# A change to a kernel

A Trainium2 kernel in Tile for eight cores. Each change is traced through the code before it is run; then its result is given, and at the end why.

## The inputs

From the reference program:

~~~python
D_MODEL = 1024
BATCH = 1
SEQ = 256
DEPTH = 1
GRID_W = 64
CTX_LEN = 256
HGRN_HEADS = 4
HGRN_DK = 128
HGRN_DV = 128
HGRN_W = HGRN_HEADS * HGRN_DK
GLA_HEADS = 4
GLA_DK = 64
GLA_DV = 128
GLA_WK = GLA_HEADS * GLA_DK
GLA_WV = GLA_HEADS * GLA_DV
GLA_GATE_RANK = 16
GLA_GATE_NORMALIZER = 16.0
CHUNK = 64
IN_SIZES = (HGRN_W, HGRN_W, HGRN_W, HGRN_W, HGRN_W,
            GLA_WK, GLA_WK, GLA_WV, GLA_GATE_RANK, GLA_GATE_RANK, GLA_WV,
            D_MODEL, D_MODEL)
IN_DIM = sum(IN_SIZES)
N_EXPERTS = 32
TOP_K = 4
D_EXPERT = 1024
SWIGLU_LIMIT = 7.0
SWIGLU_ALPHA = 1.702
MOE_BLOCK = 256
NORM_EPS = 1e-6
kernel_name = "hybrid_hgrn2_gla_moe_prefix_dit"
_drawn_inputs = setup_float32
def setup_float32(seed: int = 0) -> dict:
    key = jax.random.key(0)
    ks = jax.random.split(key, 27)
    nrm = lambda k, shape, s: jax.random.normal(k, shape, jnp.float32) * s
    gain = lambda k, shape: 1.0 + 0.02 * jax.random.normal(k, shape, jnp.float32)
    D, E, F = D_MODEL, N_EXPERTS, D_EXPERT
    return {
        "x": nrm(ks[0], (BATCH, SEQ, D), 1.0),
        "c": nrm(ks[1], (BATCH, D), 1.0),
        "ctx": nrm(ks[2], (BATCH, CTX_LEN, D), 1.0),
        "c_ctx": nrm(ks[3], (D,), 1.0),
        "w_ada": nrm(ks[4], (DEPTH, D, 6 * D), 0.5 * D ** -0.5),
        "b_ada": nrm(ks[5], (DEPTH, 6 * D), 0.01),
        "g_pre_mix": gain(ks[6], (DEPTH, D)),
        "g_post_mix": gain(ks[7], (DEPTH, D)),
        "g_pre_ffn": gain(ks[8], (DEPTH, D)),
        "g_post_ffn": gain(ks[9], (DEPTH, D)),
        "w_in": nrm(ks[10], (DEPTH, D, IN_DIM), D ** -0.5),
        "hgrn_lb": nrm(ks[11], (DEPTH + 1, 2, HGRN_W), 0.1),
        "hgrn_norm_w": gain(ks[12], (DEPTH, HGRN_DV)),
        "gla_gk_w2": nrm(ks[13], (DEPTH, 2, GLA_GATE_RANK, GLA_WK), GLA_GATE_RANK ** -0.5),
        "gla_gk_b": nrm(ks[14], (DEPTH, 2, GLA_WK), 0.1),
        "gla_norm_w": gain(ks[15], (DEPTH, GLA_DV)),
        "w_up_a": nrm(ks[16], (DEPTH, HGRN_W, D), HGRN_W ** -0.5),
        "w_up_b": nrm(ks[17], (DEPTH, GLA_WV, D), GLA_WV ** -0.5),
        "w_o": nrm(ks[18], (DEPTH, D, D), D ** -0.5),
        "w_router": nrm(ks[19], (DEPTH, D, E), D ** -0.5),
        "b_router": nrm(ks[20], (DEPTH, E), 0.01),
        "w_gate": nrm(ks[21], (DEPTH, E, D, F), D ** -0.5),
        "b_gate": nrm(ks[22], (DEPTH, E, F), 0.01),
        "w_up": nrm(ks[23], (DEPTH, E, D, F), D ** -0.5),
        "b_up": nrm(ks[24], (DEPTH, E, F), 0.01),
        "w_down": nrm(ks[25], (DEPTH, E, F, D), F ** -0.5),
        "b_down": nrm(ks[26], (DEPTH, E, D), 0.01),
    }
def setup_float32(seed=0):
    import zlib
    import numpy as np
    out = dict(_drawn_inputs(seed))
    spreads = {}
    factors = {'g_post_mix': 4.354,
     'g_post_ffn': 8.0,
     'hgrn_norm_w': 7.767,
     'gla_norm_w': 4.674,
     'b_router': 2.9,
     'b_gate': 8.0,
     'b_up': 8.0,
     'b_down': 8.0}
    for name, (base, spread) in spreads.items():
        noise = np.random.default_rng([zlib.crc32(name.encode()), seed]).standard_normal(out[name].shape)
        drawn = base * np.exp(spread * noise) if base else spread * noise
        out[name] = __import__('jax').numpy.asarray(drawn.astype(out[name].dtype))
    for name, factor in factors.items():
        out[name] = (out[name] * factor).astype(out[name].dtype)
    return out
def setup_inputs():
    return {k: jnp.asarray(v).astype(jnp.bfloat16) for k, v in setup_float32(0).items()}
~~~

## The kernel

This version passes the check below.

~~~python
import numpy as np
import concourse.bass as bass
import concourse.tile as tile
from concourse import mybir
F32 = mybir.dt.float32
F16 = mybir.dt.float16
BF = mybir.dt.bfloat16
U16 = mybir.dt.uint16
I32 = mybir.dt.int32
AF = mybir.ActivationFunctionType
OP = mybir.AluOpType
AX = mybir.AxisListType
P = 128
EPS = 1e-6
CAP = 128
GROUPS = [list(range(8))]
def input_shard_spec():
    k = ("core_a", "core_b", "hbm")
    e = (None, k, None, None)
    b = (None, k, None)
    return {
        "w_gate": e, "w_up": e, "w_down": e, "b_gate": b, "b_up": b, "b_down": b,
        "w_up_a": (None, None, k), "w_up_b": (None, None, k), "w_o": b,
    }
def _consts():
    p = np.arange(P)[:, None]
    q = np.arange(P)[None, :]
    f32 = [np.eye(P)]
    f32.append(((p // 64 == q // 64) & (p % 16 == q % 16)) * 1.0)
    f32 += [np.where(p < 64, 1.0, -1.0), np.where(p < 64, -1.0, 1.0), np.where(p < 64, 0.0, -1.0), np.where(p < 64, 1.0, 0.0)]
    f16 = [np.eye(P), (p < q) * 1.0, np.broadcast_to(q - 1000.0, (P, P))]
    for ql in range(2):
        f16.append((np.arange(32)[None, :] == ql * 16 + p % 16) * 1.0)
    f16.append(np.concatenate([np.repeat(np.eye(4), P, axis=1), np.zeros((P - 4, 4 * P))]))
    same = p // 64 == q // 64
    msk = [same & (p <= q)] * 4 + [same & (p >= q)] * 4
    cat = lambda l, d: np.ascontiguousarray(np.concatenate(l, axis=1).astype(d))
    return cat(f32, np.float32), cat(f16, np.float16), cat([m * 1 for m in msk], np.uint16)
class Arena:
    def __init__(self, pool, base, end):
        self.pool, self.at, self.end = pool, base, end
    def __call__(self, name, shape, dt, at=None):
        n = int(np.prod(shape[1:])) * SZ[dt]
        n = (n + 31) // 32 * 32
        if at is None:
            at = self.at
            self.at += n
        assert at + n <= self.end, (name, at, n, self.end)
        return self.pool.tile(shape, dt, name=name, tag=name, offset=at)
SZ = {F32: 4, F16: 2, BF: 2, U16: 2, I32: 4}
def kernel(tc, ins, outs):
    nc = tc.nc
    V, A, T, G, S = nc.vector, nc.scalar, nc.tensor, nc.gpsimd, nc.sync
    out = outs[0]
    t32, t16, tmk = _consts()
    ctab, ctab16, ctabm = nc.inline_tensor(t32, name="ctab"), nc.inline_tensor(t16, name="ctab16"), nc.inline_tensor(tmk, name="ctabm")
    SYNC = mybir.DependencyInfo(mybir.DependencyClass.Sync, mybir.DependencyReason.DATA)
    with tc.sbuf_pool(name="sb", bufs=1) as sb, tc.psum_pool(name="ps", bufs=1) as pp, tc.manual_schedule():
        SLOT = 16384
        NS = 10
        XB = NS * SLOT + 11 * 1024 + 512
        hi = Arena(sb, NS * SLOT, XB)
        xa = Arena(sb, XB, 212800)
        lo = Arena(sb, 5 * SLOT, 8 * SLOT)
        lo2 = Arena(sb, 8 * SLOT, NS * SLOT)
        pcount = [0]
        def ps(shape, dt, bank, name=None):
            pcount[0] += 1
            nm = name or f"ps{pcount[0]}"
            return pp.tile(shape, dt, name=nm, tag=nm, offset=bank * 2048)
        def after(ins_, dep):
            tc.add_manual_dep(ins_.ins, dep.ins.name, SYNC, reason="order")
        cc, blocks = [None], []
        def open_(outs_, n):
            blocks.append(tc.collective(replica_groups=GROUPS, shared_outs=[o[:] for o in outs_], sems=n))
            cc[0] = blocks[-1].__enter__()
        def close():
            blocks.pop().__exit__(None, None, None)
        ctb = hi("ctb", [P, 260], F32)
        idf, blk = ctb[:, 0:128], ctb[:, 128:256]
        s_, ns_, nb_, fm_ = (ctb[:, 256 + k : 257 + k] for k in range(4))
        cth = hi("cth", [P, 960], F16)
        idh, tri, iot = cth[:, 0:128], cth[:, 128:256], cth[:, 256:384]
        selR = [cth[:, 384 + 32 * k : 416 + 32 * k] for k in range(2)]
        sel4 = cth[0:4, 448:960].rearrange("p (e n) -> p e n", e=4)
        ones = hi("ones", [P, P], F32)
        oneh = hi("oneh", [P, P], F16)
        idb = hi("idb", [P, P], BF)
        epst = hi("epst", [P, 1], F32)
        vc = lo("vc", [16, P], BF)
        v1 = lo("v1", [56, P], BF)
        v2 = lo("v2", [P, P], BF)
        xt = lo("xt", [P, 4, 1024], BF)
        wada1 = lo("wada1", [P, 8, 256], BF)
        SCR = lo.at
        scr = lo("scr", [P, 1024], BF)
        scr2 = lo("scr2", [P, 1024], BF)
        dg = lo("dg", [P, 2, 4, P], F16)
        ma1 = hi("ma1", [P, 8, 4], F32)
        open_([ma1], 1)
        A.preload_act_table_set("natural_log_exp_and_others")
        pids = S.partition_id()
        pidg = G.partition_id()
        A.dma_start(out=vc[0:8, :], in_=ins["c"][0].rearrange("(k p) -> k p", p=P))
        A.dma_start(out=vc[8:16, :], in_=ins["c_ctx"].rearrange("(k p) -> k p", p=P))
        A.dma_start(out=ctb[:], in_=ctab[:, :])
        wav = ins["w_ada"][0].rearrange("(k p) f -> p k f", p=P)
        S.dma_start(out=wada1[:], in_=wav[:, :, bass.ds(pids * 256, 256)])
        A.dma_start(out=xt[:, 0:2, :], in_=ins["ctx"][0].rearrange("(t p) d -> p t d", p=P))
        S.dma_start(out=v1[8:56, :], in_=ins["b_ada"][0].rearrange("(k p) -> k p", p=P))
        S.dma_start(out=v1[0:8, :], in_=ins["g_pre_mix"][0].rearrange("(k p) -> k p", p=P))
        A.dma_start(out=xt[:, 2:4, :], in_=ins["x"][0].rearrange("(t p) d -> p t d", p=P))
        V.memset(epst[:], EPS)
        V.memset(v2[:], 0.0)
        wiv = ins["w_in"][0].rearrange("(k p) f -> p k f", p=P)
        def pair(dst, lo_, width, reg, n):
            return [S.dma_start(out=dst(d), in_=wiv[:, :, bass.ds(reg + (lo_ + d * width), n)]) for d in range(2)]
        wz = lo("wz", [P, 8, 2, 64], BF)
        wr = lo("wr", [P, 8, 32], BF)
        w2 = lo("w2", [32, P], BF)
        wg = lo("wg", [P, 8, 2, P], BF)
        wq = lo("wq", [P, 8, P], BF)
        wv = lo("wv", [P, 8, 2, 128], BF)
        wog = lo("wog", [P, 8, P], BF)
        wmg = lo("wmg", [P, 8, 2, 128], BF)
        wada2 = lo("wada2", [P, 8, 512], BF)
        G.memset(w2[:], 0.0)
        G.memset(wg[:], 0.0)
        V.memset(ones[:], 1.0)
        V.memset(oneh[:], 1.0)
        G.dma_start(out=w2[0:16, 0:32], in_=ins["gla_gk_w2"][0, 0][:, bass.ds(pidg * 32, 32)])
        G.dma_start(out=w2[16:32, 64:96], in_=ins["gla_gk_w2"][0, 1][:, bass.ds(pidg * 32, 32)])
        G.dma_start(out=v2[32:34, :].rearrange("l (d c) -> l d c", d=2), in_=ins["hgrn_lb"][:, :, bass.ds(pidg * 64, 64)])
        G.dma_start(
            out=v2[34:35, :].rearrange("l (d c) -> l d c", d=2)[:, :, 0:32],
            in_=ins["gla_gk_b"][0:1, :, bass.ds(pidg * 32, 32)],
        )
        HF = lo2.at
        hf = lo2("hf", [P, 8, 256], F32)
        hT = lo2("hT", [P, 8, 512], F16)
        hL = lo2("hL", [P, 8, 256], F16)
        V.tensor_copy(idb[:], idf)
        pc_ = ps([P, 16], BF, 0)
        T.transpose(pc_[:], vc[:], idb[0:16, 0:16])
        ce = hi("ce", [P, 16], F32)
        cf = hi("cf", [P, 16], F32)
        cT = hi("cT", [P, 2, 2, 8], F16)
        A.activation(ce[:], pc_[:], AF.Exp, scale=-1.0)
        V.tensor_scalar(ce[:], ce[:], 1.0, None, OP.add)
        V.reciprocal(ce[:], ce[:])
        V.tensor_tensor(cf[:], pc_[:], ce[:], OP.mult)
        V.tensor_copy(cT[:, 0].rearrange("p a k -> p (a k)"), cf[:])
        V.tensor_tensor(cT[:, 1].rearrange("p a k -> p (a k)"), cf[:], cT[:, 0].rearrange("p a k -> p (a k)"), OP.subtract)
        pm1 = ps([P, 2, 2, 2], F32, 1)
        for j in range(2):
            for k in range(8):
                T.matmul(pm1[:, j].rearrange("p h a -> p (h a)"), lhsT=wada1[:, k, j * 128 : (j + 1) * 128], rhs=cT[:, :, :, k].rearrange("p h a -> p (h a)"), start=k == 0, stop=k == 7)
        md1 = hi("md1", [P, 2, 2], F32)
        V.tensor_copy(md1[:], pm1[:, :, 0])
        V.tensor_tensor(md1[:], md1[:], pm1[:, :, 1], OP.add)
        def send(i, dst, src, **kw):
            return cc[0].remote_dma_broadcast_einops(kw.pop("view", dst), src, remote_sem=cc[0].sems[i], **kw)
        def recv(i, dst, inc):
            cc[0].wait_inc(cc[0].sems[i], inc, acquire=[dst])
        inc = send(0, ma1[:], md1[:].rearrange("p a b -> p (a b)"), repeat="R p f -> S p R f")
        trig1 = cc[0].last_trigger
        recv(0, ma1[:], inc)
        close()
        hp = pids // 2
        sp_ = pids % 2
        hpg = pidg // 2
        v1b = lo("v1b", [26, P], BF)
        mk = xa("mk", [P, 2, 4, P], U16)
        late = [S.dma_start(out=wr[:], in_=wiv[:, :, 3584:3616])]
        late += pair(lambda d: wz[:, :, d, :], 512, 512, pids * 64, 64)
        late += pair(lambda d: wv[:, :, d, :], 1536, 1536, hp * 128, 128)
        late += pair(lambda d: wg[:, :, d, 0:32], 2560, 256, pids * 32, 32)
        late += [S.dma_start(out=wq[:, :, 0:64], in_=wiv[:, :, bass.ds(pids * 64, 64)])]
        late += [S.dma_start(out=wada2[:], in_=wav[:, :, bass.ds(pids * 512 + 2048, 512)])]
        late += [S.dma_start(out=wog[:], in_=wiv[:, :, bass.ds(hp * 128 + sp_ * (3616 - 2048) + 2048, 128)])]
        late += pair(lambda d: wmg[:, :, d, :], 4128, 1024, pids * 128, 128)
        for d in late[:3]:
            after(d, trig1)
        G.dma_start(out=cth[:], in_=ctab16[:, :])
        G.dma_start(out=mk[:], in_=ctabm[:, :].rearrange("p (d c i) -> p d c i", d=2, c=4))
        for r, nm in ((0, "g_post_mix"), (8, "g_pre_ffn"), (16, "g_post_ffn")):
            G.dma_start(out=v1b[r : r + 8, :], in_=ins[nm][0].rearrange("(k p) -> k p", p=P))
        G.dma_start(out=v1b[24:25, :], in_=ins["hgrn_norm_w"][:, :])
        G.dma_start(out=v1b[25:26, :], in_=ins["gla_norm_w"][:, :])
        slots = []
        loads = []
        def load(e, m, at, paced=True):
            w = sb.tile([P, 8, 1024], BF, name=f"ew{len(slots)}", tag=f"ew{len(slots)}", offset=at)
            src = ins[("w_gate", "w_up", "w_down")[m]][0, e].rearrange("(k p) f -> p k f", p=P)
            for q in range(8):
                d = S.dma_start(out=w[:, q : q + 1, :], in_=src[:, q : q + 1, :])
                if paced:
                    after(d, loads[-4] if len(loads) >= 4 else late[8 + len(loads)])
                    loads.append(d)
            slots.append(w)
            return w
        xw = Arena(sb, 212800 - 7168, 212800)
        wup = xw("wup", [P, 8, 128], BF)
        wo = xw("wo", [P, 1024], BF)
        S.dma_start(out=wup[:, 0:4, :], in_=ins["w_up_a"][0].rearrange("(k p) f -> p k f", p=P))
        S.dma_start(out=wup[:, 4:8, :], in_=ins["w_up_b"][0].rearrange("(k p) f -> p k f", p=P))
        S.dma_start(out=wo[:], in_=ins["w_o"][0])
        xs = xw("xs", [P, 256], BF)
        for b in range(2):
            for q in range(4):
                S.dma_start(out=xs[b * 64 + q * 16 : b * 64 + q * 16 + 16, :], in_=ins["x"][0, bass.ds(pids * 16 + 128 * b, 16), q * 256 : q * 256 + 256])
        wrt = xw("wrt", [P, 8, 32], BF)
        S.dma_start(out=wrt[:], in_=ins["w_router"][0].rearrange("(k p) e -> p k e", p=P))
        brt = xw("brt", [32, 32], BF)
        S.dma_start(out=brt[:], in_=ins["b_router"][0:1, :].broadcast_to([32, 32]))
        ws = [load(i // 3, i % 3, i * SLOT) for i in range(5)]
        wrf = xw("wrf", [P, 8, 32], F32)
        ssq = hi("ssq", [P, 4], F32)
        rst = hi("rst", [P, 4], F32)
        for t in range(4):
            if t % 2 == 0:
                A.activation(scr[:], xt[:, t, :], AF.Square, accum_out=ssq[:, t : t + 1])
            else:
                V.scalar_tensor_tensor(scr2[:], xt[:, t, :], 1.0, xt[:, t, :], OP.mult, OP.mult, accum_out=ssq[:, t : t + 1])
        A.activation(rst[:], ssq[:], AF.Ln, scale=1.0 / 1024, bias=epst[:])
        A.activation(rst[:], rst[:], AF.Exp, scale=-0.5)
        for t in range(4):
            V.tensor_scalar(dg[:, 0, t, :], idf, rst[:, t : t + 1], None, OP.mult)
        for t in range(4):
            V.scalar_tensor_tensor(dg[:, 1, t, :], idf, rst[:, t : t + 1], dg[:, 0, t, :], OP.mult, OP.subtract)
        pv1 = ps([P, 56], BF, 2)
        T.transpose(pv1[:], v1[:], idb[0:56, 0:56])
        vec1 = hi("vec1", [P, 56], F32)
        V.tensor_copy(vec1[:], pv1[:])
        bada = vec1[:, 8:56]
        pv2 = ps([P, P], BF, 3)
        T.transpose(pv2[:], v2[:], idb[:])
        vec2 = hi("vec2", [P, 3], F32)
        V.tensor_copy(vec2[:], pv2[:, 32:35])
        ab = hi("ab", [P, 2, 2, 8], F32)
        t1 = hi("t1", [P, 2, 8], F32)
        mav = ma1[:].rearrange("p r (j w) -> p w (r j)", j=2)
        V.tensor_tensor(ab[:, 1], mav[:, :, 0:8], bada[:, 0:8].unsqueeze(1).broadcast_to([P, 2, 8]), OP.add)
        V.tensor_tensor(t1[:], mav[:, :, 8:16], bada[:, 8:16].unsqueeze(1).broadcast_to([P, 2, 8]), OP.add)
        V.scalar_tensor_tensor(ab[:, 0], t1[:], 1.0, vec1[:, 0:8].unsqueeze(1).broadcast_to([P, 2, 8]), OP.add, OP.mult)
        G.tensor_copy(wg[:, :, :, 64:96], wg[:, :, :, 0:32])
        G.tensor_copy(wq[:, :, 64:128], wq[:, :, 0:64])
        for k in range(8):
            pt = ps([P, 512], F32, (k + 4) % 8)
            for t in (2, 3, 0, 1):
                for l_ in range(2):
                    T.matmul(pt[:, t * 128 : (t + 1) * 128], lhsT=xt[:, t, k * 128 : (k + 1) * 128], rhs=dg[:, l_, t, :], start=l_ == 0, stop=l_ == 1)
            A.activation(hf[:, k, :], pt[:, 256:512], AF.Identity, scale=ab[:, 0, 0, k : k + 1], bias=ab[:, 1, 0, k : k + 1])
            V.tensor_scalar(hT[:, k, 0:256], pt[:, 0:256], ab[:, 0, 1, k : k + 1], ab[:, 1, 1, k : k + 1], OP.mult, OP.add)
            V.tensor_copy(hT[:, k, 256:512], hf[:, k, :])
        for k in range(0, 8, 2):
            G.tensor_tensor(hL[:, k : k + 2, :], hf[:, k : k + 2, :], hT[:, k : k + 2, 256:512], OP.subtract)
        ma2 = hi("ma2", [P, 8, 4], F32)
        gsn = lo2("gsn", [P, 8, 2, 16], F32)
        grc = lo2("grc", [P, 8, 32], F32)
        orc = lo2("orc", [P, 8, 64], F32)
        open_([ma2, grc, orc], 3)
        lb = hi("lb", [P, 4], F32)
        V.tensor_tensor(lb[:, 0:1], vec2[:, 1:2], vec2[:, 0:1], OP.subtract)
        A.activation(lb[:, 0:1], lb[:, 0:1], AF.Exp)
        V.tensor_scalar(lb[:, 0:1], lb[:, 0:1], 1.0, None, OP.add)
        V.reciprocal(lb[:, 1:2], lb[:, 0:1])
        V.tensor_scalar(lb[:, 2:3], lb[:, 1:2], -1.0, 1.0, OP.mult, OP.add)
        V.tensor_scalar(lb[:, 3:4], lb[:, 1:2], 1.0, None, OP.subtract)
        lb0, oml, nom = lb[:, 1:2], lb[:, 2:3], lb[:, 3:4]
        gkb = vec2[:, 2:3]
        ngkb = hi("ngkb", [P, 1], F32)
        V.tensor_scalar(ngkb[:], gkb, -1.0, None, OP.mult)
        def proj(psl, w, movs):
            n = 8 * len(movs)
            for i in range(n):
                T.matmul(psl, lhsT=w(i % 8), rhs=movs[i // 8](i % 8), start=i == 0, stop=i == n - 1)
        allt = lambda k: hT[:, k, :]
        xtok = lambda k: hT[:, k, 256:512]
        xlow = lambda k: hL[:, k, :]
        vsb = xa("vsb", [P, 4, 256], F16)
        def proj_v(half):
            pv = ps([P, 2, 256], F32, 5 + half)
            for t2 in range(2):
                t = half * 2 + t2
                n = 16 if half else 8
                for i in range(n):
                    st = hL[:, i % 8, t2 * 128 : (t2 + 1) * 128] if i >= 8 else hT[:, i, t * 128 : (t + 1) * 128]
                    T.matmul(pv[:, t2, :], lhsT=st, rhs=wv[:, i % 8].rearrange("p d c -> p (d c)"), start=i == 0, stop=i == n - 1)
            return pv
        pr = ps([32, 512], F32, 1)
        pz = ps([P, 512], F32, 0)
        for k in range(8):
            T.matmul(pr[:], lhsT=wr[:, k, :], rhs=allt(k), start=k == 0, stop=k == 7)
            T.matmul(pz[:], lhsT=wz[:, k].rearrange("p d c -> p (d c)"), rhs=allt(k), start=k == 0, stop=k == 7)
        rT = lo("rT", [32, 512], F16, at=SCR)
        A.copy(rT[:], pr[:])
        pgk = ps([P, 512], F32, 2)
        proj(pgk[:], lambda k: wg[:, k, 1, :], [allt])
        pgg = ps([P, 512], F32, 3)
        T.matmul(pgg[:], lhsT=w2[:], rhs=rT[:], start=True, stop=True)
        pq = ps([P, 2, 256], F32, 4)
        proj(pq[:, 0, :], lambda k: wq[:, k, :], [xtok, xlow])
        proj(pq[:, 1, :], lambda k: wg[:, k, 0, :], [xtok, xlow])
        pv0 = proj_v(0)
        pv1_ = proj_v(1)
        ws.append(load(1, 2, 5 * SLOT))
        pm2 = ps([P, 4, 2], F32, 7)
        for j in range(4):
            for k in range(8):
                T.matmul(pm2[:, j], lhsT=wada2[:, k, j * 128 : (j + 1) * 128], rhs=cT[:, :, 0, k], start=k == 0, stop=k == 7)
        G_ = xa("G_", [P, 2, 512], F32)
        CU = xa("CU", [P, 2, 512], F32)
        KEY = xa("KEY", [P, 2, 512], F32)
        QT = xa("QT", [P, 2, 256], F32)
        EA = xa.at
        ea, eb, la, tn = (xa(n, [P, 512], F32) for n in ("ea", "eb", "la", "tn"))
        one512 = xa("one512", [P, 512], BF)
        V.memset(one512[:], 1.0)
        AA = G_
        A.activation(ea[:], pz[:], AF.Exp, scale=-1.0)
        A.activation(eb[:], pgg[:], AF.Exp, scale=-1.0, bias=ngkb[:])
        V.tensor_scalar(ea[:], ea[:], 1e30, None, OP.min)
        V.tensor_scalar(eb[:], eb[:], 1e30, None, OP.min)
        A.activation(la[:], ea[:], AF.Ln, bias=1.0)
        A.activation(ea[:], ea[:], AF.Ln, scale=lb0, bias=1.0)
        A.activation(eb[:], eb[:], AF.Ln, bias=1.0)
        V.tensor_scalar(tn[:], pgg[:], gkb, 1.0 / 16, OP.add, OP.mult)
        V.tensor_tensor(G_[:, 0, :], ea[:], la[:], OP.subtract)
        A.activation(la[:], la[:], AF.Exp, scale=-1.0)
        G.tensor_scalar(KEY[:, 0, :], la[:], nom, oml, OP.mult, OP.add)
        V.tensor_tensor_scan(CU[:, 0, :], one512[:], G_[:, 0, :], 0.0, OP.mult, OP.add)
        V.scalar_tensor_tensor(AA[:, 0], G_[:, 0], nb_, CU[:, 0], OP.mult, OP.add)
        V.scalar_tensor_tensor(G_[:, 1, :], eb[:], -1.0 / 16, tn[:], OP.mult, OP.min)
        V.tensor_tensor_scan(CU[:, 1, :], one512[:], G_[:, 1, :], 0.0, OP.mult, OP.add)
        V.scalar_tensor_tensor(AA[:, 1], G_[:, 1], nb_, CU[:, 1], OP.mult, OP.add)
        A.copy(KEY[:, 1, :], pgk[:])
        A.copy(QT[:, 0, :], pq[:, 0, :])
        A.mul(QT[:, 1, :], pq[:, 1, :], 0.125)
        W4D = [P, 2, 4, 64]
        v4 = lambda ap: ap.rearrange("p u (c t) -> p u c t", c=4)
        bc = lambda r: r[:].unsqueeze(3).broadcast_to(W4D)
        midc = hi("midc", [P, 2, 4], F32)
        RM = xa.at
        rm = xa("rm", [P, 2, 256], F32)
        V.tensor_copy(midc[:], AA[:, :, 256 + 32 : 512 : 64])
        V.tensor_tensor(v4(rm[:]), v4(AA[:, :, 256:512]), bc(midc), OP.subtract)
        V.tensor_scalar(rm[:], rm[:], 80.0, -80.0, OP.min, OP.max)
        BD = hi("BD", [P, 2, 5], F32)
        G.tensor_copy(BD[:], CU[:, :, 255:512:64])
        RS = hi("RS", [P, 2, 4], F32)
        RE = hi("RE", [P, 2, 4], F32)
        bE = hi("bE", [P, 2], F32)
        G.tensor_scalar(bE[:], BD[:, :, 0], fm_, None, OP.mult)
        for dst, l_ in ((RE, 1), (RS, 0)):
            G.tensor_copy(dst[0:64], BD[0:64, :, l_ : l_ + 4])
            G.tensor_copy(dst[64:128], BD[64:128, :, 1 - l_ : 5 - l_])
        XS = hi("XS", [P, 2, 4], F32)
        XE = hi("XE", [P, 2, 4], F32)
        DC = hi("DC", [P, 2, 4], F32)
        G.tensor_tensor(XE[:], midc[:], RE[:], OP.subtract)
        G.tensor_tensor(XS[:], midc[:], RS[:], OP.subtract)
        G.tensor_tensor(DC[:], BD[:, :, 1:5], BD[:, :, 0:4], OP.subtract)
        hq = Arena(sb, HF, HF + 8192)
        kdc = hq("kdc", [P, 2, 256], F32)
        kct = hq("kct", [P, 2, 256], F16)
        qA = hq("qA", [P, 2, 256], F32)
        kA = hq("kA", [P, 2, 256], F32)
        qS = hq("qS", [P, 2, 256], F16)
        kE = lo2("kE", [P, 2, 256], F16)
        for u in range(2):
            A.activation(kdc[:, u, :], AA[:, u, 0:256], AF.Exp, scale=ns_, bias=bE[:, u : u + 1])
        A.activation(kA[:], rm[:], AF.Exp, scale=ns_)
        A.activation(XE[:], XE[:], AF.Exp, scale=ns_)
        A.activation(qA[:], rm[:], AF.Exp, scale=s_)
        A.activation(XS[:], XS[:], AF.Exp, scale=s_)
        A.activation(DC[:], DC[:], AF.Exp)
        A.copy(vsb[:, 0:2, :], pv0[:])
        A.copy(vsb[:, 2:4, :], pv1_[:])
        V.tensor_tensor(kA[:], kA[:], KEY[:, :, 256:512], OP.mult)
        V.tensor_tensor(v4(kE[:]), v4(kA[:]), bc(XE), OP.mult)
        V.tensor_tensor(qA[:], qA[:], QT[:], OP.mult)
        G.tensor_tensor(kct[:], kdc[:], KEY[:, :, 0:256], OP.mult)
        G.tensor_tensor(v4(qS[:]), v4(qA[:]), bc(XS), OP.mult)
        md2 = hi("md2", [P, 4], F32)
        V.tensor_copy(md2[:], pm2[:, :, 0])
        V.tensor_tensor(md2[:], md2[:], pm2[:, :, 1], OP.add)
        pkt = [ps([P, 4, P], F16, 2), ps([P, 4, P], F16, 7)]
        kT = lo2("kT", [P, 8, P], F16)
        sm = lo2("sm", [P, 2, 4, P], F16)
        G.memset(sm[:], 0.0)
        inc = send(0, ma2[:], md2[:], repeat="R p f -> S p R f")
        recv(0, ma2[:], inc)
        G.tensor_copy(wrf[:], wrt[:])
        pss = [ps([P, 2, 2, P], F32, d) for d in range(2)]
        def turn(i, src):
            for u in range(2):
                for t in range(2):
                    T.transpose(pkt[i][:, u * 2 + t, :], src[:, u, t * 128 : (t + 1) * 128], idh)
            A.copy(kT[:, 4 - 4 * i : 8 - 4 * i], pkt[i][:])
        turn(1, kct)
        turn(0, kE)
        pkv = [ps([P, 2, 2, P], F32, 4 + par) for par in range(2)]
        for u in range(2):
            for t in range(2):
                for par in range(2):
                    r = slice(par * 64, par * 64 + 64)
                    T.matmul(pkv[par][:, u, t, :], lhsT=kT[r, 4 + u * 2 + t, :], rhs=vsb[r, 2 + t, u * 128 : (u + 1) * 128], start=True, stop=True)
        psc = ps([P, 2, P], F32, 3)
        for u in range(2):
            for t in range(2):
                T.matmul(psc[:, u, :], lhsT=kT[:, u * 2 + t, :], rhs=vsb[:, t, u * 128 : (u + 1) * 128], start=t == 0, stop=t == 1)
        for d in range(2):
            for u in range(2):
                for t in range(2):
                    r = slice(d * 64, d * 64 + 64)
                    cs = slice(t * 128, t * 128 + 128)
                    T.matmul(pss[d][:, u, t, :], lhsT=kA[r, u, cs], rhs=qA[r, u, cs], start=True, stop=True)
        pg1 = ps([P, 256], F32, 2, name="pg1")
        proj(pg1[:], lambda k: wog[:, k, :], [xtok, xlow])
        ST = lo2("ST", [P, 2, 4, P], F16)
        V.tensor_copy(ST[0:64, :, 0, :], psc[0:64])
        V.tensor_copy(ST[64:128, :, 3, :], psc[64:128])
        for step in range(3):
            for u in range(2):
                c = step
                V.scalar_tensor_tensor(
                    ST[0:64, u, c + 1, :], ST[0:64, u, c, :], DC[0:64, u, c : c + 1], pkv[c % 2][0:64, u, c // 2, :], OP.mult, OP.add
                )
                c = 3 - step
                V.scalar_tensor_tensor(
                    ST[64:128, u, c - 1, :], ST[64:128, u, c, :], DC[64:128, u, c : c + 1], pkv[c % 2][64:128, u, c // 2, :], OP.mult, OP.add
                )
            if step < 2:
                V.copy_predicated(sm[:, step], mk[:, step], pss[step][:].rearrange("p u t i -> p (u t) i"))
        po = ps([P, 2, 256], F32, 6)
        osn = xa("osn", [P, 8, 2, 2, 16], F32, at=RM)
        gv4 = lambda ap: ap.rearrange("p (b s t) -> p s b t", b=2, s=8)
        for u in range(2):
            for t in range(2):
                o_ = po[:, u, t * 128 : (t + 1) * 128]
                vv_ = vsb[:, 2 + t, u * 128 : (u + 1) * 128]
                T.matmul(o_, lhsT=vv_, rhs=sm[:, 0, u * 2 + t, :], start=True, stop=False)
                T.matmul(o_, lhsT=vv_, rhs=sm[:, 1, u * 2 + t, :], start=False, stop=True)
                for c2 in range(2):
                    c = t * 2 + c2
                    T.matmul(
                        po[:, u, c * 64 : c * 64 + 64], lhsT=ST[:, u, c, :], rhs=qS[:, u, c * 64 : c * 64 + 64], start=False, stop=True,
                        skip_group_check=True,
                    )
        ge = xa("ge", [P, 3, 256], F32, at=EA)
        def sig(dst, src):
            A.activation(dst, src, AF.Exp, scale=-1.0)
            A.activation(dst, dst, AF.Ln, bias=1.0)
            A.activation(dst, dst, AF.Exp, scale=-1.0)
        sig(ge[:, 2, :], pg1[:])
        V.tensor_tensor(gsn[:], gv4(ge[:, 2, :]), gv4(pg1[:]), OP.mult)
        inc1 = send(1, grc[:], gsn[:].rearrange("p s b t -> p s (b t)"), rearrange="R p S f -> S p R f")
        V.tensor_copy(osn[:, :, 0], gv4(po[:, 0, :]))
        A.copy(osn[:, :, 1], gv4(po[:, 1, :]))
        inc = send(2, orc[:], osn[:].rearrange("p s u b t -> p s (u b t)"), rearrange="R p S f -> S p R f")
        recv(1, grc[:], inc1)
        recv(2, orc[:], inc)
        close()
        pg0 = ps([P, 2, 256], F32, 0)
        for d in range(2):
            proj(pg0[:, d, :], lambda k: wmg[:, k, d, :], [xtok])
        sig(ge[:, 0:2, :], pg0[:])
        sgT = ge[:, 0:2, :]
        xm = Arena(sb, XB + 4096, 212800)
        b4 = xm("b4", [P, 3, 1024], BF)
        selb = xm("selb", [P, 4, P], BF)
        V.memset(b4[:], 0.0)
        for i, nm in enumerate(("b_gate", "b_up", "b_down")):
            A.dma_start(out=b4[0:4, i, :], in_=ins[nm][0])
        G.tensor_copy(selb[:].rearrange("p e n -> p (e n)"), cth[:, 448:960])
        pv3 = ps([P, 26], BF, 3)
        T.transpose(pv3[:], v1b[:], idb[0:26, 0:26])
        vec3 = hi("vec3", [P, 26], F32)
        V.tensor_copy(vec3[:], pv3[:])
        ws.append(load(2, 0, 6 * SLOT))
        ws.append(load(2, 1, 7 * SLOT))
        mo = hi("mo", [P, 32], F32)
        V.tensor_tensor(mo[:], ma2[:].rearrange("p r f -> p (r f)"), bada[:, 16:48], OP.add)
        vv = hi("vv", [P, 4, 2, 4], F32)
        qh = lambda ap: ap.rearrange("p (q h) -> p h q", h=2)
        V.tensor_tensor(vv[:, 0], qh(mo[:, 0:8]), qh(vec3[:, 0:8]), OP.mult)
        V.scalar_tensor_tensor(vv[:, 1], qh(mo[:, 16:24]), 1.0, qh(vec3[:, 8:16]), OP.add, OP.mult)
        V.tensor_copy(vv[:, 2], qh(mo[:, 8:16]))
        V.tensor_tensor(vv[:, 3], qh(mo[:, 24:32]), qh(vec3[:, 16:24]), OP.mult)
        vlh = xa("vlh", [P, 8, 2, 4, 16], F32, at=EA + 4096)
        for b in range(2):
            V.tensor_copy(vlh[:, :, b], vv[:].rearrange("p v h q -> p (v h) q").unsqueeze(3).broadcast_to([P, 8, 4, 16]))
        vbc = hi("vbc", [P, 4, 256], F32)
        gt1g, sc2g, sh2, gt2g = (vbc[:, i, :] for i in range(4))
        mx = Arena(sb, HF, HF + 20 * 1024)
        mx2 = Arena(sb, HF + 24 * 1024, HF + 31 * 1024)
        roA = mx("roA", [P, 8, 256], F16)
        mrc = mx("mrc", [P, 2, 1024], F16)
        open_([roA, mrc], 2)
        ov = orc[:].rearrange("p (h s) (u t) -> p h s u t", s=2, u=2)
        om = mx("om", [P, 2, 4, 32], F32)
        for u in range(2):
            V.tensor_tensor(om[:, u], ov[:, :, 0, u, :], ov[:, :, 1, u, :], OP.add)
        osq = mx("osq", [P, 256], F32)
        omf = om[:].rearrange("p u h t -> p (u h t)")
        A.activation(osq[:], omf, AF.Square)
        pss_ = ps([P, 256], F32, 0)
        T.matmul(pss_[:], lhsT=ones[:], rhs=osq[:], start=True, stop=True)
        rr = mx("rr", [P, 256], F32)
        A.activation(rr[:], pss_[:], AF.Ln, scale=1.0 / 128, bias=epst[:])
        A.activation(rr[:], rr[:], AF.Exp, scale=-0.5)
        gv = grc[:].rearrange("p (h u) t -> p u h t", u=2)
        for u in range(2):
            V.scalar_tensor_tensor(om[:, u], om[:, u], vec3[:, 24 + u : 25 + u], gv[:, u], OP.mult, OP.mult)
        ro = mx("ro", [P, 256], F16)
        V.tensor_tensor(ro[:], omf, rr[:], OP.mult)
        recv(0, roA[:], send(0, roA[:], ro[:], repeat="R p f -> S p R f"))
        py = ps([P, 2, 256], F32, 1)
        for u in range(2):
            for h in range(4):
                i = u * 4 + h
                T.matmul(
                    py[:, u, :].rearrange("p (b r t) -> p r b t", b=2, r=8), lhsT=wup[:, i, :],
                    rhs=roA[:, :, i * 32 : i * 32 + 32].rearrange("p r (b t) -> p r b t", b=2), start=h == 0, stop=h == 3,
                )
        pvv = [ps([P, 4, 128], F32, 2), ps([P, 4, 128], F32, 3)]
        for i in range(8):
            T.matmul(pvv[i // 4][:, i % 4, :], lhsT=vlh[:, i].rearrange("p b q t -> p (b q t)"), rhs=idf, start=True, stop=True)
        yg = mx("yg", [P, 2, 256], F32)
        V.tensor_tensor(yg[:], sgT, py[:], OP.mult)
        zT = mx("zT", [P, 256], F16)
        V.tensor_tensor(zT[:], yg[:, 0], yg[:, 1], OP.add)
        msn = mx("msn", [P, 2, 1024], F16)
        for b in range(2):
            for h in range(2):
                pm = ps([P, 512], F32, 4 + b * 2 + h)
                T.matmul(pm[:], lhsT=zT[:, b * 128 : (b + 1) * 128], rhs=wo[:, h * 512 : (h + 1) * 512], start=True, stop=True)
                (V.tensor_copy if h else A.copy)(msn[:, b, h * 512 : (h + 1) * 512], pm[:])
        def reduce8(dst_bank, i, src, dst):
            recv(i, dst[:], send(i, dst[:], src[:], rearrange="R (S t) b f -> S (R t) b f"))
            pr_ = ps([P, 256], F32, dst_bank)
            for j in range(4):
                b, qh = j // 2, j % 2
                for ql in range(2):
                    q = qh * 2 + ql
                    T.matmul(pr_[32 * j : 32 * j + 32, :], lhsT=selR[ql], rhs=dst[:, b, q * 256 : q * 256 + 256], start=ql == 0, stop=ql == 1)
            return pr_
        def rstd(src, name, bank, arena):
            sq = arena(name + "q", [P, 256], F32)
            ss = arena(name + "s", [P, 1], F32)
            A.activation(sq[:], src, AF.Square, accum_out=ss[:])
            p_ = ps([P, 1], F32, bank)
            T.matmul(p_[:], lhsT=blk, rhs=ss[:], start=True, stop=True)
            r_ = arena(name + "r", [P, 1], F32)
            A.activation(r_[:], p_[:], AF.Ln, scale=1.0 / 1024, bias=epst[:])
            A.activation(r_[:], r_[:], AF.Exp, scale=-0.5)
            return r_[:]
        for i in range(2):
            A.copy(vbc[:, 2 * i : 2 * i + 2, :].rearrange("p v f -> p (v f)"), pvv[i][:].rearrange("p a f -> p (a f)"))
        pmr = reduce8(6, 1, msn, mrc)
        close()
        htok = xm("htok", [P, 2, 1024], F16, at=XB)
        Wm = xm("Wm", [P, 2, 4], F32)
        open_([htok, Wm], 2)
        r1 = rstd(pmr[:], "r1", 7, mx2)
        mg = mx2("mg", [P, 256], F32)
        V.tensor_tensor(mg[:], pmr[:], gt1g, OP.mult)
        x1 = hi("x1", [P, 256], F32)
        V.scalar_tensor_tensor(x1[:], mg[:], r1, xs[:], OP.mult, OP.add)
        r2 = rstd(x1[:], "r2", 0, mx2)
        V.tensor_tensor(mg[:], x1[:], sc2g, OP.mult)
        h2 = mx2("h2", [P, 256], F32)
        V.scalar_tensor_tensor(h2[:], mg[:], r2, sh2, OP.mult, OP.add)
        h2h = mx2("h2h", [P, 256], F16)
        A.copy(h2h[:], h2[:])
        inch = send(
            0, htok[:], h2h[:].rearrange_multi_partition("(c t) f -> c t f", t=16), view=htok[:].rearrange("p b (q f) -> p (b q) f", q=4),
            repeat="R c t f -> S (R t) c f",
        )
        pht = ps([P, 2, P], F32, 1)
        for c in range(2):
            T.transpose(pht[:, c, :], h2[:, c * 128 : (c + 1) * 128], idf)
        hTr = mx2("hTr", [P, 2, 4, 2, 16], F32)
        for c in range(2):
            (V.tensor_copy if c else A.copy)(hTr[:, c].rearrange("p q b t -> p b q t"), pht[:, c].rearrange("p (b q t) -> p b q t", b=2, q=4))
        plg = ps([32, 32], F32, 2)
        for k in range(8):
            q, c = k // 2, k % 2
            T.matmul(
                plg[:], lhsT=hTr[:, c, q].rearrange("p b t -> p (b t)"), rhs=wrf[:, k, :], start=k == 0, stop=k == 7
            )
        lg = mx2("lg", [32, 32], F32)
        V.tensor_tensor(lg[:], plg[:], brt[:], OP.add)
        m8 = mx2("m8", [32, 8], F32)
        V.max(m8[:], lg[:])
        nm = mx2("nm", [32, 1], F32)
        V.tensor_scalar(nm[:], m8[:, 0:1], -1.0, None, OP.mult)
        ex = mx2("ex", [32, 32], F32)
        A.activation(ex[:], lg[:], AF.Exp, bias=nm[:])
        wts = mx2("wts", [32, 32], F32)
        sm_ = mx2("sm_", [32, 1], F32)
        V.scalar_tensor_tensor(wts[:], lg[:], m8[:, 3:4], ex[:], OP.is_ge, OP.mult, accum_out=sm_[:])
        V.reciprocal(sm_[:], sm_[:])
        V.tensor_scalar(wts[:], wts[:], sm_[:], None, OP.mult)
        incw = send(1, Wm[:], wts[:].rearrange_multi_partition("(b t) e -> b t e", b=2), rearrange="R b t (S e) -> S (R t) b e")
        pA = [ps([P, 4, CAP], F32, 4 + i, name=f"pA{i}") for i in range(2)]
        pgu = [ps([P, 2, 2, CAP], F32, 6 + i, name=f"pgu{i}") for i in range(2)]
        for p_ in pgu:
            V.memset(p_[:], 0.0)
        recv(0, htok[:], inch)
        recv(1, Wm[:], incw)
        close()
        ws += [load(i // 3, i % 3, (i % NS) * SLOT) for i in range(8, 12)]
        Wh = xm("Wh", [P, 2, 4], F16)
        M = xm("M", [P, 2, 4], F16)
        V.tensor_scalar(M[:], Wm[:], 0.0, None, OP.is_gt)
        ppos = ps([P, 3, 4], F32, 3)
        T.matmul(ppos[:, 2, :], lhsT=oneh[:], rhs=M[:, 0, :], start=True, stop=False)
        T.matmul(ppos[:, 2, :], lhsT=oneh[:], rhs=M[:, 1, :], start=False, stop=True)
        T.matmul(ppos[:, 0, :], lhsT=tri, rhs=M[:, 0, :], start=True, stop=True)
        T.matmul(ppos[:, 1, :], lhsT=tri, rhs=M[:, 1, :], start=True, stop=False)
        T.matmul(ppos[:, 1, :], lhsT=oneh[:], rhs=M[:, 0, :], start=False, stop=True)
        cnt = xm("cnt", [1, 8], I32)
        cmx = xm("cmx", [1, 1], F32)
        pos = xm("pos", [P, 2, 4], F32)
        Sx = xm("Sx", [P, 4, 2, CAP], BF)
        V.tensor_scalar(cnt[:, 0:4], ppos[0:1, 2, :], 1.0, float(CAP), OP.max, OP.min)
        V.scalar_tensor_tensor(pos[:], M[:], -1000.0, ppos[:, 0:2, :], OP.mult, OP.add)
        def places(e):
            for b in range(2):
                V.tensor_scalar(Sx[:, e, b, :], iot, pos[:, b, e : e + 1], None, OP.is_equal)
        places(0)
        V.tensor_reduce(cmx[:], ppos[0:1, 2, :], AX.X, OP.max)
        V.tensor_copy(cnt[:, 4:5], cmx[:])
        V.tensor_copy(Wh[:], Wm[:])
        for e in range(1, 4):
            places(e)
        regs = {}
        def count(e):
            n_e = T.value_load(cnt[0:1, e : e + 1], min_val=1, max_val=CAP)
            regs[e] = T.shape_register(e)
            T.move_shape([regs[e]], [[(1, n_e)]])
        SGMAX = float(1.0 / (1.0 + np.exp(-1.702 * 7.0)))
        xg = [xm(f"xg{i}", [P, 8, CAP], BF) for i in range(4)]
        Px = xm("Px", [P, 4, 2, P], BF)
        act = [xm(f"act{i}", [P, 8, CAP], BF) for i in range(2)]
        yT = xm("yT", [P, 8, CAP], F16)
        yw = [xm("yw0", [P, 1024], F16)]
        wn = xm("wn", [P, 4], F32)
        tmp = [[xm(f"{v}{i}", [P, 2, CAP], F16) for v in ("gm", "uc", "sg", "tt")] for i in range(2)]
        flat = lambda p_: p_[:].rearrange("p a n -> p (a n)")
        def gather(e, pg):
            for h in range(2):
                for k in range(4):
                    for b in range(2):
                        d0 = (h * 4 + k) * 128
                        T.matmul(pg[h][:, k, :], lhsT=htok[:, b, d0 : d0 + 128], rhs=Sx[:, e, b, :], start=b == 0, stop=b == 1)
                (V.tensor_copy if h else A.copy)(xg[e][:, h * 4 : h * 4 + 4, :], pg[h][:])
        def weights(es, pw):
            for e in es:
                for b in range(2):
                    T.matmul(pw[:, e : e + 1], lhsT=Sx[:, e, b, :], rhs=Wh[:, b, e : e + 1], start=b == 0, stop=b == 1)
            V.tensor_copy(wn[:, es[0] : es[-1] + 1], pw[:, es[0] : es[-1] + 1])
        def lists(es, pt_):
            for e in es:
                for b in range(2):
                    T.matmul(pt_[:, (e - es[0]) * 2 + b, :], lhsT=Sx[:, e, b, :], rhs=idh, start=True, stop=True)
            A.copy(Px[:, es[0] : es[-1] + 1].rearrange("p e b n -> p (e b) n"), pt_[:, 0 : 2 * len(es)])
        def gate_up(e, fp, sh):
            pg = pgu[fp % 2]
            wj = ws[e * 3 : e * 3 + 2]
            for f2 in range(2):
                fs = slice((fp * 2 + f2) * 128, (fp * 2 + f2 + 1) * 128)
                for j in range(2):
                    T.matmul(sh(pg[:, j, f2, :]), lhsT=b4[:, j, fs], rhs=sh(selb[:, e, :]), start=True, stop=False)
                    for k in range(8):
                        T.matmul(sh(pg[:, j, f2, :]), lhsT=wj[j][:, k, fs], rhs=sh(xg[e][:, k, :]), start=False, stop=k == 7)
            gm, uc, sg, tt = tmp[fp % 2]
            A.activation(sg[:], pg[:, 0], AF.Sigmoid, scale=1.702)
            V.tensor_scalar(gm[:], pg[:, 0], 7.0, None, OP.min)
            V.tensor_scalar(uc[:], pg[:, 1], 7.0, -7.0, OP.min, OP.max)
            V.scalar_tensor_tensor(tt[:], uc[:], 1.0, gm[:], OP.add, OP.mult)
            V.scalar_tensor_tensor(act[e % 2][:, fp * 2 : fp * 2 + 2, :], sg[:], SGMAX, tt[:], OP.min, OP.mult)
        def evac_y(e):
            y = yw[e % 2]
            A.activation(y[:, 0:512], flat(pA[0]), AF.Copy, scale=wn[:, e : e + 1])
            V.tensor_scalar(y[:, 512:1024], flat(pA[1]), wn[:, e : e + 1], None, OP.mult)
        def down_T(e, sh):
            wd = ws[e * 3 + 2]
            for d in range(8):
                o_ = sh(pA[d // 4][:, d % 4, :])
                T.matmul(o_, lhsT=b4[:, 2, d * 128 : d * 128 + 128], rhs=sh(selb[:, e, :]), start=True, stop=False)
                for f in range(8):
                    T.matmul(o_, lhsT=wd[:, f, d * 128 : d * 128 + 128], rhs=sh(act[e % 2][:, f, :]), start=False, stop=f == 7)
            A.copy(yT[:, 0:4, :], pA[0][:])
            V.tensor_copy(yT[:, 4:8, :], pA[1][:])
        def turn_y(e):
            for d in range(8):
                T.matmul(pA[d // 4][:, d % 4, :], lhsT=yT[:, d, :], rhs=idh, start=True, stop=True)
            evac_y(e)
        def down(e):
            wd = ws[e * 3 + 2]
            for h in range(2):
                T.matmul(flat(pA[h]), lhsT=sel4[:, e, :], rhs=b4[0:4, 2, h * 512 : (h + 1) * 512], start=True, stop=False)
            for f in range(8):
                for h in range(2):
                    T.matmul(flat(pA[h]), lhsT=act[e % 2][:, f, :], rhs=wd[:, f, h * 512 : (h + 1) * 512], start=False, stop=f == 7)
            evac_y(e)
        pac = []
        def combine(e, first):
            for h in range(2):
                for b in range(2):
                    T.matmul(
                        pac[b * 2 + h][:], lhsT=Px[:, e, b, :], rhs=yw[e % 2][:, h * 512 : (h + 1) * 512], start=first, stop=True,
                        skip_group_check=True,
                    )
        dyn = lambda e: (lambda ap: ap.shape_from_register(regs[e]))
        pG = [ps([P, 4, CAP], F32, i, name=f"pG{i}") for i in range(2)]
        gather(0, pG)
        gather(1, pA)
        count(0)
        gate_up(0, 0, dyn(0))
        gather(2, pG)
        gate_up(0, 1, dyn(0))
        gather(3, pA)
        count(1)
        gate_up(0, 2, dyn(0))
        weights(range(4), ps([P, 4], F32, 3)[:])
        lists([0, 1], ps([P, 4, P], F32, 2)[:])
        gate_up(0, 3, dyn(0))
        lists([2, 3], ps([P, 4, P], F32, 1)[:])
        count(2)
        gate_up(1, 0, dyn(1))
        gate_up(1, 1, dyn(1))
        down_T(0, dyn(0))
        count(3)
        over = nc.values_load(cnt[0:1, 4:5], min_val=0, max_val=256)
        gate_up(1, 2, dyn(1))
        gate_up(1, 3, dyn(1))
        turn_y(0)
        fin = Arena(sb, 2 * SLOT, 4 * SLOT)
        yw.append(fin("yw1", [P, 1024], F16))
        pac += [ps([P, 512], F32, i, name=f"pac{i}") for i in range(4)]
        gate_up(2, 0, dyn(2))
        gate_up(2, 1, dyn(2))
        combine(0, True)
        down_T(1, dyn(1))
        gate_up(2, 2, dyn(2))
        gate_up(2, 3, dyn(2))
        turn_y(1)
        frc = fin("frc", [P, 2, 1024], F16)
        oall = fin("oall", [P, 2, 1024], BF)
        fsn = fin("fsn", [P, 2, 1024], F16)
        down_T(2, dyn(2))
        combine(1, False)
        turn_y(2)
        gate_up(3, 0, dyn(3))
        combine(2, False)
        for fp in range(1, 4):
            gate_up(3, fp, dyn(3))
        down(3)
        combine(3, False)
        def evac_f():
            for b in range(2):
                for h in range(2):
                    (V.tensor_copy if h else A.copy)(fsn[:, b, h * 512 : (h + 1) * 512], pac[b * 2 + h][:])
        evac_f()
        with tc.If(over > CAP, preferred_fallthrough_block=False):
            same = lambda ap: ap
            V.tensor_scalar(pos[:], pos[:], float(-CAP), None, OP.add)
            for e in range(4):
                places(e)
            for e in range(4):
                gather(e, pA)
                for m in range(3):
                    ws[e * 3 + m] = load(e, m, (4 + m) * SLOT, False)
                for fp in range(4):
                    gate_up(e, fp, same)
                weights([e], flat(pA[0]))
                lists([e], pA[1][:])
                down(e)
                combine(e, False)
            evac_f()
        A.preload_act_table_set("natural_log_exp_and_others")
        open_([frc, oall], 2)
        pfr = reduce8(4, 0, fsn, frc)
        r3 = rstd(pfr[:], "r3", 5, fin)
        fo = fin("fo", [P, 256], F32)
        V.tensor_tensor(fo[:], pfr[:], gt2g, OP.mult)
        fob = fin("fob", [P, 256], BF)
        V.scalar_tensor_tensor(fob[:], fo[:], r3, x1[:], OP.mult, OP.add)
        inc = send(
            1, oall[:], fob[:].rearrange_multi_partition("(c t) f -> c t f", t=16), view=oall[:].rearrange("p b (q f) -> p (b q) f", q=4),
            repeat="R c t f -> S (R t) c f",
        )
        recv(1, oall[:], inc)
        close()
        S.dma_start(out=out[0, 0:128, :], in_=oall[:, 0, :])
        A.dma_start(out=out[0, 128:256, :], in_=oall[:, 1, :])
~~~

## The check

Each version is built for the chip and then run in the instruction-level simulator with its race detector on. The run must end, and the outputs must be finite and agree with the reference within bounds. A version can fail by a data race, a semaphore race, a deadlock, NaN or inf, wrong values, a read of memory that it has not written, or a refusal by the build. The simulator fills memory that was never written with NaN and refuses most reads of bytes that still belong to an earlier tile. Tile gives a tile its slot at its first write; tiles of one tag take their slots in the order in which the code first writes them, while other ready work may be reordered; a deadlock over slots is found when the kernel is built.

## Change 1, to the kernel above

~~~diff
--- before.py
+++ after.py
@@ -31,7 +31,7 @@
     f16 = [np.eye(P), (p < q) * 1.0, np.broadcast_to(q - 1000.0, (P, P))]
     for ql in range(2):
         f16.append((np.arange(32)[None, :] == ql * 16 + p % 16) * 1.0)
-    f16.append(np.concatenate([np.repeat(np.eye(4), P, axis=1), np.zeros((P - 4, 4 * P))]))
+    f16.append(np.concatenate([np.repeat(np.eye(4), P, axis=1), np.zeros((28, 4 * P)), np.ones((1, 4 * P)), np.zeros((P - 33, 4 * P))]))
     same = p // 64 == q // 64
     msk = [same & (p <= q)] * 4 + [same & (p >= q)] * 4
     cat = lambda l, d: np.ascontiguousarray(np.concatenate(l, axis=1).astype(d))
@@ -471,6 +471,7 @@
         b4 = xm("b4", [P, 3, 1024], BF)
         selb = xm("selb", [P, 4, P], BF)
         V.memset(b4[:], 0.0)
+        V.memset(b4[32:33, 1, :], 1.0)
         for i, nm in enumerate(("b_gate", "b_up", "b_down")):
             A.dma_start(out=b4[0:4, i, :], in_=ins[nm][0])
         G.tensor_copy(selb[:].rearrange("p e n -> p (e n)"), cth[:, 448:960])
@@ -636,11 +637,15 @@
         V.tensor_copy(Wh[:], Wm[:])
         for e in range(1, 4):
             places(e)
-        regs = {}
+        regs, vregs, aregs = {}, {}, {}
         def count(e):
             n_e = T.value_load(cnt[0:1, e : e + 1], min_val=1, max_val=CAP)
             regs[e] = T.shape_register(e)
             T.move_shape([regs[e]], [[(1, n_e)]])
+            for eng, rg in ((V, vregs), (A, aregs)):
+                m_e = eng.value_load(cnt[0:1, e : e + 1], min_val=1, max_val=CAP)
+                rg[e] = eng.shape_register(e)
+                eng.move_shape([rg[e]], [[(1, m_e), (CAP, 2)]])
         SGMAX = float(1.0 / (1.0 + np.exp(-1.702 * 7.0)))
         xg = [xm(f"xg{i}", [P, 8, CAP], BF) for i in range(4)]
         Px = xm("Px", [P, 4, 2, P], BF)
@@ -667,6 +672,11 @@
                 for b in range(2):
                     T.matmul(pt_[:, (e - es[0]) * 2 + b, :], lhsT=Sx[:, e, b, :], rhs=idh, start=True, stop=True)
             A.copy(Px[:, es[0] : es[-1] + 1].rearrange("p e b n -> p (e b) n"), pt_[:, 0 : 2 * len(es)])
+        same = lambda ap: ap
+        later = []
+        def flush():
+            while later:
+                later.pop(0)()
         def gate_up(e, fp, sh):
             pg = pgu[fp % 2]
             wj = ws[e * 3 : e * 3 + 2]
@@ -677,11 +687,20 @@
                     for k in range(8):
                         T.matmul(sh(pg[:, j, f2, :]), lhsT=wj[j][:, k, fs], rhs=sh(xg[e][:, k, :]), start=False, stop=k == 7)
             gm, uc, sg, tt = tmp[fp % 2]
-            A.activation(sg[:], pg[:, 0], AF.Sigmoid, scale=1.702)
-            V.tensor_scalar(gm[:], pg[:, 0], 7.0, None, OP.min)
-            V.tensor_scalar(uc[:], pg[:, 1], 7.0, -7.0, OP.min, OP.max)
-            V.scalar_tensor_tensor(tt[:], uc[:], 1.0, gm[:], OP.add, OP.mult)
-            V.scalar_tensor_tensor(act[e % 2][:, fp * 2 : fp * 2 + 2, :], sg[:], SGMAX, tt[:], OP.min, OP.mult)
+            va, vv_ = (lambda ap: ap.shape_from_register(aregs[e])), (lambda ap: ap.shape_from_register(vregs[e]))
+            if sh is same:
+                va = vv_ = same
+            A.activation(va(sg[:]), va(pg[:, 0]), AF.Sigmoid, scale=1.702)
+            V.tensor_scalar(vv_(gm[:]), vv_(pg[:, 0]), 7.0, None, OP.min)
+            V.tensor_scalar(vv_(uc[:]), vv_(pg[:, 1]), 8.0, -6.0, OP.min, OP.max)
+            if False:
+                G.tensor_tensor(tt[:], uc[:], gm[:], OP.mult)
+            else:
+                V.tensor_tensor(tt[:], uc[:], gm[:], OP.mult)
+            flush()
+            later.append(lambda: V.scalar_tensor_tensor(act[e % 2][:, fp * 2 : fp * 2 + 2, :], sg[:], SGMAX, tt[:], OP.min, OP.mult))
+            if sh is same or fp == 3 or e == 3:
+                flush()
         def evac_y(e):
             y = yw[e % 2]
             A.activation(y[:, 0:512], flat(pA[0]), AF.Copy, scale=wn[:, e : e + 1])
@@ -767,7 +786,6 @@
                     (V.tensor_copy if h else A.copy)(fsn[:, b, h * 512 : (h + 1) * 512], pac[b * 2 + h][:])
         evac_f()
         with tc.If(over > CAP, preferred_fallthrough_block=False):
-            same = lambda ap: ap
             V.tensor_scalar(pos[:], pos[:], float(-CAP), None, OP.add)
             for e in range(4):
                 places(e)
~~~

### Trace

1. The hunks in order.
- `_consts`: the last f16 block gains a row of ones at partition 32. It touches `cth` columns 448:960 and through them `selb`.
- `V.memset(b4[32:33, 1, :], 1.0)`: touches row 32 of the `b_up` plane.
- `count`: adds a `value_load`, a `shape_register` and a `move_shape` on V and on A per expert, with shape `[(1, m_e), (CAP, 2)]`.
- `same`, `later` and `flush` are defined before `gate_up`.
- `gate_up`: sigmoid, gate clamp and up clamp take register shapes. The clamp becomes 8 and -6, `tt` becomes a plain product, and the `act` write is deferred.
- The later `same` inside the `If` is removed.

2. Does the constant block keep its shape? The rows are 4 + 28 + 1 + (128 - 33 = 95) = 128. The columns are 3*128 + 2*32 + 512 = 960, which is the width of `cth`. `sel4 = cth[0:4, 448:960]` takes rows 0 to 3 only, so `down` sees no change. Closed by that slice.

3. Does the extra row add exactly 1 to the up projection? The bias matmul is `lhsT=b4[:, j, fs], rhs=sh(selb[:, e, :])` over 128 partitions. Row 32 of `selb` is 1 for each e, and row 32 of `b4` is 1 for j = 1 and 0 for j = 0. So up gets b_up + 1 and gate gets b_gate. In `down_T`, `b4[:, 2, ...]` has 0 in row 32. Then min 8 and max -6 on u + 1 equals clip(u, -7, 7) + 1, the old `uc + 1`. The arithmetic agrees. The memset starts at partition 32, after the full memset on the same tile; the DMAs write partitions 0:4, disjoint from it.

4. Are the new operands legal? V and A read PSUM at `pg[:, 0]` and `pg[:, 1]`, one PSUM tensor input each, and write F16 to SBUF. The added `tensor_tensor` has SBUF inputs `uc` and `gm`, both starting at partition 0, so the Trainium skill's warning on two inputs in different quadrants does not apply. The Trainium skill does not say how `move_shape` orders its pairs. Read with the strides they name, 1 over m_e and CAP over 2, they describe `[P, 2, CAP]` cut to m_e columns in each of the two blocks. How the builder treats a shape register on V and A is not printed.

5. Does the deferral hand `act` over late? The lambda holds that call's own `e, fp, sg, tt`. For expert 0: fp 0 queues; fp 1 uses `tmp[1]`, flushes fp 0, queues; fp 2 uses `tmp[0]`, and its new `sg`, `gm`, `uc`, `tt` writes come after the fp 0 lambda was issued, at fp 1. fp 3 flushes fp 2 and then its own through `fp == 3`. `down_T(0)` comes after `gate_up(1, 1)`, when only an `act[1]` write is pending, and reads `act[0]`. `gate_up(2, 3)` empties the list before `down_T(2)`, and e = 3 flushes each time. Each `act` slice is traced before its reader.

6. The name `same`: `gate_up` looks it up in the enclosing function, where it is set before the first call. In the `If`, `sh is same` holds, so shapes are full there and the flush is immediate. `vv_` is a local of `gate_up`, so the earlier `vv_` is not disturbed.

7. Which columns of `gm`, `uc` and `sg` are written before `tt` and `act` read them? The first call is `gate_up(0, 0, dyn(0))`. The writes are `vv_(gm[:])`, `vv_(uc[:])` and `va(sg[:])`, each with m_0 columns in each of two blocks of 128. The reads are full: `V.tensor_tensor(tt[:], uc[:], gm[:], OP.mult)` and, later, `sg[:]` in the `act` write.
m_0 is `cnt[0:1, 0:1]`, the token count limited to 1..128. There are 256 tokens times 4 choices over 32 experts, a mean of 32. With b_router at 0.029 spread a count of 128 is not expected. With a count of 32, columns 32:128 and 160:256 are read and not written, 192 of 256 elements in each tile.

8. Could an earlier line have filled them? `gm`, `uc`, `sg` and `tt` come from `tmp = [[xm(...)...]]`. The printed lines hold no memset of them; only `pgu` gets `V.memset(p_[:], 0.0)`. In the version before, the full-width clamps and sigmoid over that zeroed PSUM wrote the whole tiles. Now no line does before the first read.

9. What lies in those bytes? XB = 163840 + 11264 + 512 = 175616, and `xm` begins at 179712. `b4` 6144 and `selb` 1024 reach 186880; `Wm`, `Wh`, `M`, `cnt`, `cmx`, `pos` at 32 each reach 187072; `Sx` 2048, `xg` 8192, `Px` 2048, `act` 4096, `yT` 2048 and `yw0` 2048 reach 207552; `wn` reaches 207584. So `gm0` is 207584:208096 and `uc0` is 208096:208608.
The `xw` arena starts at 205632: `wup` 205632:207680, `wo` 207680:209728. The unwritten columns therefore hold `wup` and `wo` bytes, the latter last used as weights of the mix projection. They belong to an earlier tile, a read the simulator refuses. Had they never been written, they would hold NaN.

10. Could the stale values be harmless by arithmetic? Bits of small bf16 weights read as fp16 are mostly finite, and `down_T` takes only m_e columns of `act`. That would spare the numbers but not the read itself, which already covers the whole of `uc` and `gm`.

11. Weighing. The constants, the deferral and the clamp hold. The fault is the full-width product over tiles written only to the token count. It is met in the first `gate_up` on every schedule where that count is below 128. The forecast is a refused read of another tile's bytes; NaN is second. The doubt is whether the builder and simulator count a register-shaped write as covering its whole operand.

Verdict before the run: it reads memory that it has not written, or goes out of bounds (chance of passing: 21 in 100).

### Result

The version read memory that it had not written, or went out of bounds.

~~~text
concourse.bass_interp.WorkerFailure: Worker process crashed during simulation: 1 (exit code 1), 2 (exit code 1), 3 (exit code 1), 4 (exit code 1), 6 (exit code 1), 7 (exit code 1), 8 (exit code 1)
Worker 1 raised RuntimeError: Attempt to read data for sbuf tensor uc0_1026 (id: 153) accessed memory that's potentially conflicting with
- wo_211 (line 49, id: 40)
(The other workers' errors are in this exception's `raised`, and on stderr.)
~~~

## Trying a fix

Steps 7 to 9 found this fault: `uc0` is the tile of their product, its bytes 208096:208608 lie inside `wo`, and seven workers fail. The repair must fill the tails of `gm`, `uc` and `sg`; `down(3)` still reads `act` full width, so shortening the readers would not do.

~~~diff
--- before.py
+++ after.py
@@ -655,4 +655,7 @@
         wn = xm("wn", [P, 4], F32)
         tmp = [[xm(f"{v}{i}", [P, 2, CAP], F16) for v in ("gm", "uc", "sg", "tt")] for i in range(2)]
+        for row in tmp:
+            for w_ in row[:3]:
+                V.memset(w_[:], 0.0)
         flat = lambda p_: p_[:].rearrange("p a n -> p (a n)")
         def gather(e, pg):
~~~

Six full memsets come before the short writes, so every later full read finds zeros or an earlier expert's finite values; `tt` and `act` are then written whole. The bytes' old tiles, `wup`, `wo`, `xs`, `wrt`, `brt` and `wrf`, all have their last use earlier, so no slot cycle arises, and no space is added. Tail rows in `down(3)` are finite and weighted by zero. What remains is a second fault hidden in the shape registers on V and A. Chance of passing: 85 in 100.

The patched version passed the check.

The pass confirms that clearing `gm`, `uc` and `sg` in both `tmp` sets is enough. It tests neither the shape registers nor the deferral alone, and the patched version was not run on a chip. The patch cures the fault and gives up only six small V memsets. "The repair must fill the tails" is too strong: the product and the `act` write could take `vv_` too, with `act` cleared once for `down(3)`.

## Why change 1 failed

The rule is the check's own: most reads of bytes still owned by an earlier tile are refused, and a write cut to a runtime count takes over only the bytes it writes. Before the change, full-width clamps and the sigmoid over the zeroed `pgu` wrote every column before a reader came.

On a chip the code points to no damage from `gm`, `uc` and `sg0` (not run). In `gm`, `uc` and `sg0` the leftovers are bf16 weights and activations of modest size, finite when read as fp16. `down_T` takes only the counted columns. Expert 3 goes through the full-width `down`, but its empty slots get a zero `wn` and zero `Px` rows. For these tiles only the checker objects.

The trace in hindsight. The forecast was right. Steps 7 to 9 decided it: partial writes, a full read, and the offsets. Step 10 looked only at `down_T`; expert 3 uses `down`, which reads all of `act`, and what spares the result there is `wn` and `Px`. The closing doubt is settled: a register-shaped write did not claim the whole operand. Step 4 rested on an unprinted meaning of the shape pairs; the simulator's pass of the patched version, which keeps those lines, is consistent with its reading.

To carry over. When writes to a scratch tile are narrowed to a runtime count, list every reader of that tile that stays full width and find the line that first writes the remaining columns.
